# A change to a kernel

A Trainium2 kernel in raw Bass. Each change is traced through the code before it is run; then its result is given, and at the end why.

## The inputs

From the reference program:

~~~python
D_MODEL = 1024
BATCH = 1
SEQ = 512
DEPTH = 2
N_MIXERS = 2
N_RWKV = (DEPTH + 1) // 2
N_CONV = DEPTH // 2
RWKV_HEAD = 64
RWKV_HEADS = D_MODEL // RWKV_HEAD
D_DECAY_LORA = 64
D_AAA_LORA = 64
D_GATE_LORA = 128
N_LERP = 6
LNX_EPS = RWKV_HEAD * 1e-5
CONV_WIDTH = 31
CONV_LN_EPS = 1e-5
N_GROUPS = 4
EXPERTS_PER_GROUP = 8
N_EXPERTS = N_GROUPS * EXPERTS_PER_GROUP
TOP_K = 2
D_EXPERT = D_MODEL // 4
RMS_EPS = 1e-6
kernel_name = "hybrid_rwkv7_conformer_hmoe"
_drawn_inputs = setup_inputs
def setup_inputs(seed: int = 0) -> dict:
    key = jax.random.key(seed)
    ks = iter(jax.random.split(key, 64))
    D, f = D_MODEL, jnp.float32
    def nrm(shape, scale):
        return jax.random.normal(next(ks), shape, f) * scale
    def unif(shape, lo, hi):
        return jax.random.uniform(next(ks), shape, f, lo, hi)
    n_idx = jnp.arange(D, dtype=f) / (D - 1)
    w0_base = -7.0 + 5.0 * n_idx ** 0.9 + 0.5
    inp = {}
    inp["x"] = nrm((BATCH, SEQ, D), 1.0)
    inp["norm1_g"] = 1.0 + nrm((DEPTH, D), 0.02)
    inp["norm2_g"] = 1.0 + nrm((DEPTH, D), 0.02)
    inp["final_g"] = 1.0 + nrm((D,), 0.02)
    R = N_RWKV
    inp["rwkv_mu"] = unif((R, N_LERP, D), 0.0, 1.0)
    inp["rwkv_w_rkv"] = nrm((R, 3, D, D), D ** -0.5)
    inp["rwkv_w0"] = w0_base[None] + nrm((R, D), 0.1)
    inp["rwkv_w1"] = nrm((R, D, D_DECAY_LORA), D ** -0.5)
    inp["rwkv_w2"] = nrm((R, D_DECAY_LORA, D), 0.1 * D_DECAY_LORA ** -0.5)
    inp["rwkv_a0"] = nrm((R, D), 0.1)
    inp["rwkv_a1"] = nrm((R, D, D_AAA_LORA), D ** -0.5)
    inp["rwkv_a2"] = nrm((R, D_AAA_LORA, D), 0.1 * D_AAA_LORA ** -0.5)
    inp["rwkv_g1"] = nrm((R, D, D_GATE_LORA), D ** -0.5)
    inp["rwkv_g2"] = nrm((R, D_GATE_LORA, D), D_GATE_LORA ** -0.5)
    inp["rwkv_k_k"] = 0.85 + nrm((R, D), 0.02)
    inp["rwkv_k_a"] = 1.0 + nrm((R, D), 0.02)
    inp["rwkv_r_k"] = -0.04 + nrm((R, RWKV_HEADS, RWKV_HEAD), 0.02)
    inp["rwkv_ln_g"] = 1.0 + nrm((R, D), 0.02)
    inp["rwkv_ln_b"] = nrm((R, D), 0.02)
    inp["rwkv_w_o"] = nrm((R, D, D), D ** -0.5)
    Cn = N_CONV
    inp["conv_w_pw1"] = nrm((Cn, D, 2 * D), D ** -0.5)
    inp["conv_b_pw1"] = nrm((Cn, 2 * D), 0.02)
    inp["conv_w_dw"] = nrm((Cn, CONV_WIDTH, D), CONV_WIDTH ** -0.5)
    inp["conv_b_dw"] = nrm((Cn, D), 0.02)
    inp["conv_ln_g"] = 1.0 + nrm((Cn, D), 0.02)
    inp["conv_ln_b"] = nrm((Cn, D), 0.02)
    inp["conv_w_pw2"] = nrm((Cn, D, D), D ** -0.5)
    inp["conv_b_pw2"] = nrm((Cn, D), 0.02)
    inp["moe_w_group"] = nrm((DEPTH, D, N_GROUPS), D ** -0.5)
    inp["moe_b_group"] = nrm((DEPTH, N_GROUPS), 0.01)
    inp["moe_w_expert"] = nrm((DEPTH, D, N_EXPERTS), D ** -0.5)
    inp["moe_b_expert"] = nrm((DEPTH, N_EXPERTS), 0.01)
    inp["moe_w_gate"] = nrm((DEPTH, N_EXPERTS, D, D_EXPERT), D ** -0.5)
    inp["moe_w_up"] = nrm((DEPTH, N_EXPERTS, D, D_EXPERT), D ** -0.5)
    inp["moe_w_down"] = nrm((DEPTH, N_EXPERTS, D_EXPERT, D), D_EXPERT ** -0.5)
    return inp
def setup_inputs(seed=0):
    import zlib
    import numpy as np
    out = dict(_drawn_inputs(seed))
    spreads = {}
    factors = {'final_g': 3.004,
     'rwkv_w1': 3.97,
     'rwkv_w2': 3.971,
     'conv_b_pw1': 2.74,
     'conv_ln_b': 2.846,
     'conv_b_pw2': 3.231,
     'moe_b_expert': 2.922}
    for name, (base, spread) in spreads.items():
        noise = np.random.default_rng([zlib.crc32(name.encode()), seed]).standard_normal(out[name].shape)
        drawn = base * np.exp(spread * noise) if base else spread * noise
        out[name] = __import__('jax').numpy.asarray(drawn.astype(out[name].dtype))
    for name, factor in factors.items():
        out[name] = (out[name] * factor).astype(out[name].dtype)
    return out
~~~

## The kernel

This version passes the check below. Parts that the changes do not touch are left out, as marked.

~~~python
import numpy as np
import concourse.bass as bass
from concourse import mybir
from contextlib import ExitStack
D = 1024
T = 512
DEPTH = 2
P = 128
TT = T // P
C = D // P
N_EXP = 32
N_GRP = 4
# ... lines 13 to 23 left out
class Arena:
    def __init__(self, tensor, start=0):
        self.tensor, self.at = tensor, start
    def take(self, *shape, parts=P):
        n = 1
        for s in shape:
            n *= s
        v = self.tensor[0:parts, self.at:self.at + n]
        self.at += n
        assert self.at <= self.tensor.shape[1], (self.at, self.tensor.shape)
        if len(shape) == 2:
            v = v.rearrange("p (a b) -> p a b", b=shape[1])
        if len(shape) == 3:
            v = v.rearrange("p (a b c) -> p a b c", b=shape[1], c=shape[2])
        return v
class Steps:
    def __init__(self, sem, n=0):
        self.sem, self.n = sem, n
# ... lines 42 to 45 left out
class Signal:
    def __init__(self, made, sem, at, per_trip):
        self.made, self.sem, self.at, self.per_trip = made, sem, at, per_trip
    def by(self, trip):
        return self.per_trip * trip + self.at
    def now(self):
        assert self.made[0] % self.per_trip == self.at - 1, self.at
        self.made[0] += 1
        return self.sem
def signals(sem, n):
    made = [0]
    return [Signal(made, sem, i + 1, n) for i in range(n)]
class Turn:
    def __init__(self, sem, before):
        self.sem, self.before = sem, before
    def by(self, n):
        return self.before + n
def bass_hybrid_rwkv7_conformer_hmoe(nc, a, out):
# ... lines 64 to 71 left out
    with ctx:
        def sb(name, shape, dt=fp32):
            return ctx.enter_context(nc.sbuf_tensor(name, shape, dt))
        def sem(name):
            return ctx.enter_context(nc.semaphore(name))
# ... lines 77 to 79 left out
        earlier = sb("earlier", [P, P], bf16)
# ... lines 81 to 89 left out
        TAPS = a["conv_w_dw"].shape[1]
# ... lines 91 to 93 left out
        psum = ctx.enter_context(nc.psum_tensor("psum", [P, 8 * 512], fp32))
        bank = [psum[:, i * 512:(i + 1) * 512] for i in range(8)]
        NORM_BANKS = ((6, 7), (2, 3))
        dump = psum[:, 4 * 512:6 * 512]
# ... lines 98 to 107 left out
        stage_base = top.at
        last_region = big.shape[1] - C * T
# ... lines 110 to 133 left out
        class Moe:
            def __init__(self, layer):
# ... lines 136 to 142 left out
                hn_at = m.at
# ... lines 144 to 148 left out
                hnT_at = m.at
                self.hnT = m.take(C, T)
                self.dead_at_end = m.at
# ... lines 152 to 190 left out
                assert m.at <= last_region, m.at
# ... lines 192 to 233 left out
        def pool_constants():
            st = pool_consts
            def wait():
                nc.gpsimd.wait_ge(const_step, st.n)
            st.done(nc.gpsimd.memset(ones[:], 1.0))
            st.done(nc.gpsimd.memset(half_shift[0:SLOTS, :], -2.0))
            wait()
            st.done(nc.gpsimd.memset(half_shift[SLOTS:P, :], -1.0))
            wait()
# ... lines 243 to 324 left out
        def act_norm(m, act, tile_ready, groups):
            def columns(g):
                for t in range(*groups[g]):
                    act.wait_ge(m.hnT_in_psum.sem, m.hnT_in_psum.by(t + 1))
                    for half in range(2):
                        nc.scalar.copy(m.hnT[:, 4 * half:4 * half + 4, t * P:(t + 1) * P],
                                       bank[NORM_BANKS[t % 2][half]].rearrange("p (c t) -> p c t", t=P)
# ... lines 332 to 402 left out
        def act_moe_norm(m, mixer, act):
# ... lines 404 to 414 left out
            def columns(t):
                act.wait_ge(m.hnT_in_psum.sem, m.hnT_in_psum.by(t + 1))
                for half in range(2):
                    nc.scalar.copy(m.hnT[:, 4 * half:4 * half + 4, t * P:(t + 1) * P],
                                   bank[NORM_BANKS[t % 2][half]].rearrange("p (c t) -> p c t", t=P)
# ... lines 420 to 547 left out
        def dve_tables(m, dve, r):
# ... lines 549 to 558 left out
            for half in range(2):
                p = slice(half * SLOTS, half * SLOTS + SLOTS)
                mine = lambda x: x.rearrange("p (g b) -> p g b", b=2)[:, :, half]
# ... lines 562 to 574 left out
        def pool_moe(m, pool):
            pool.sem_inc(m.z_ready, FREE2)
            pool.sem_inc(m.gate_up_done, FREE2)
            pool.sem_inc(m.down_done, FREE2)
            pool.sem_inc(m.y_ready, FREE2)
            pool.sem_inc(m.zT_ready, FREE1)
            pool.sem_inc(m.xT_ready, FREE1)
            pool.sem_inc(m.y_free, Y_RING)
            pool.sem_inc(m.round_done, 1)
# ... lines 584 to 595 left out
            with pool.Fori(0, rounds) as r:
                pool.wait_ge(m.slot_step, TABLE_STEPS * r + GATHER_TABLE)
                pool.sem_inc(pool_tick)
                def gather(p):
                    if p >= 2:
                        pool.wait_ge(m.xT_in_psum, N_PAIRS * r + p - 1)
                        pool.sem_inc(pool_tick)
# ... lines 603 to 606 left out
                def scatter(e):
                    pool.wait_ge(m.y_ready, N_EXP * r + (FREE2 + e + 1))
                    pool.sem_inc(pool_tick)
# ... lines 610 to 613 left out
                def scattered(e):
                    pool.wait_ge(m.y_stored[e % 2], 16 * (N_EXP // 2) * r + 16 * (e // 2 + 1))
                    pool.sem_inc(m.y_free)
# ... lines 617 to 619 left out
                pool.sem_inc(pool_tick)
# ... lines 621 to 627 left out
                pool.sem_inc(m.round_done, 1)
            return rounds
        def pe_moe(m, pe):
# ... lines 631 to 633 left out
            with pe.Fori(0, rounds) as r:
                def columns(p):
                    pe.wait_ge(m.x_in[p % 2], 16 * (N_PAIRS // 2) * r + 16 * (p // 2 + 1))
                    pe.wait_ge(m.xT_ready, N_PAIRS * r + (FREE1 + p))
                    wide = m.x[p % 2].rearrange("p (f c) -> p c f", c=C)
                    for c in range(C):
                        last = nc.tensor.transpose(bank[c // 4][:, (c % 4) * P:(c % 4 + 1) * P], wide[:, c, :], ident[:])
# ... lines 641 to 645 left out
                def gate_up(e):
# ... lines 647 to 652 left out
                    for c in range(C):
                        if c == C // 2 and e:
                            flip(e - 1)
                        for half in range(2):
                            last = nc.tensor.matmul(
                                o[half * SLOTS:(half + 1) * SLOTS, 0:F_EXP].rearrange("p (u f) -> p u f", u=2),
                                m.xT[e // 2 % 2][:, c, (e % 2) * SLOTS:(e % 2 + 1) * SLOTS],
                                m.up[j][:, :, c, half * P:(half + 1) * P], start=(c == 0), stop=(c == C - 1))
                    last.then_inc(m.gate_up_done, 1)
                def down(e):
# ... lines 663 to 666 left out
                    for k in range(2):
                        for half in range(2):
                            last = nc.tensor.matmul(bank[6 + e % 2][half * SLOTS:(half + 1) * SLOTS, :],
                                                    m.zT[e % 2][:, k, :],
                                                    m.down[j][:, k, half * 512:(half + 1) * 512],
# ... lines 672 to 675 left out
                for e in range(N_EXP):
                    if e == N_EXP - 4:
                        pe.wait_ge(m.slot_step, TABLE_STEPS * r + GATHER_TABLE)
                        pe.sem_inc(pe_tick)
# ... lines 680 to 709 left out
        def dve_moe(m, dve):
            rounds = load_rounds(m, dve)
            with dve.Fori(0, rounds) as r:
                def take_rows(p):
                    dve.wait_ge(m.xT_in_psum, N_PAIRS * r + (p + 1))
                    flat = m.xT[p % 2].rearrange("p c s -> p (c s)")
                    nc.vector.tensor_copy(flat[:, 0:512], bank[0][:])
                    nc.vector.tensor_copy(flat[:, 512:1024], bank[1][:]).then_inc(m.xT_ready, 1)
# ... lines 718 to 746 left out
        CH = 64
        HD = 64
        NCH = T // CH
        CP = NCH // 2
# ... lines 751 to 754 left out
        class Rwkv:
            def __init__(self):
# ... lines 757 to 765 left out
                self.w_g2 = m.take(P)
                self.hid = m.take(2, T)
# ... lines 768 to 771 left out
                self.vsum = m.take(2 * CP)
                hn_at = m.at
# ... lines 774 to 782 left out
                self.eye = m.take(CH)
# ... lines 784 to 787 left out
                tiles = m.at
# ... lines 789 to 796 left out
                (self.sig, self.a, self.cum, self.cprev, self.wc, self.winv, self.kraw, self.rraw, self.kk2, self.at,
                 self.kka, self.km, self.kt, self.rt, self.v) = (f.take(T) for _ in range(15))
                self.wprev, self.rs, self.kkn = self.cprev, self.kk2, self.kk2
                self.bt, self.k2, self.rk = self.kka, self.km, self.sig
                self.g, self.bv = f.take(T), f.take(T)
                (self.ud, self.ld, self.lo_, self.mrb, self.lak, self.mrk, self.lv,
                 self.gi) = (lo.take(2, CP, CH) for _ in range(8))
                dead = Arena(big, hn_at)
                (self.att, self.btt, self.ktt, self.vt) = (dead.take(CP, P) for _ in range(4))
                self.dr, self.x1 = (dead.take(2, CP, 2 * CH) for _ in range(2))
                self.wz = self.dr
                (self.v1, self.u2, self.l2, self.u4, self.v2, self.l4) = (f.take(2, CP, CH) for _ in range(6))
                self.v4, self.l8, self.dt, self.mm, self.mt, self.m2 = (self.v1, self.u2, self.u4, self.l2, self.v2,
# ... lines 810 to 815 stand in the diff
                self.yc = self.dr.rearrange("p h c t -> p (h c t)")[:, 0:T]
                self.y = self.dr.rearrange("p h c t -> p (h c t)")[:, T:2 * T]
                self.ysq = self.gi.rearrange("p b c t -> p (b c t)")
                self.yr = self.x1.rearrange("p h c t -> p (h c t)")[:, T:2 * T]
                self.wo = big[:, C * T:C * T + PAIRS * D].rearrange("p (q d) -> p q d", d=D)
                self.n_params = 2
                (self.squares, self.rstd_step, self.hn_ready, self.hnT_in_psum, self.hnT_ready) = norm_turns(0)
                (self.params_in, self.masks_ready, self.vec_in, self.vec_ready, self.lora_in,
                 self.w_in, self.lora2_in, self.g2_in, self.var_read, self.projected, self.s_ps, self.s_ready, self.pair_done,
                 self.wo_in, self.mix_ps, self.mixed) = (sem("rwkv_" + n) for n in (
                    "params_in masks_ready vec_in "
                    "vec_ready lora_in w_in lora2_in g2_in var_read projected s_ps s_ready pair_done wo_in mix_ps "
                    "mixed").split())
                self.xx_ready, self.lerped = sem("rwkv_xx_ready"), sem("rwkv_lerped")
                (self.hw_in_psum, self.ha_in_psum, self.hg_in_psum) = signals(sem("rwkv_hidden_in_psum"), 3)
                (self.hw_ready, self.ha_ready, self.hg_ready) = signals(sem("rwkv_hidden"), 3)
                (self.w_ps, self.a_ps, self.k_ps, self.r_ps, self.n2_ps, self.v_ps) = signals(sem("rwkv_prepared_tensor"), 6)
                (self.sig_ready, self.a_ready, self.kraw_ready, self.kk2_ready, self.rraw_ready, self.wc_ready,
                 self.winv_ready, self.wprev_ready, self.ln_ready, self.rs_ready, self.v_ready) = signals(sem("rwkv_prepared_scalar"), 11)
                (self.pv_ready, self.cum_ready, self.cprev_ready, self.km_ready, self.k2_ready, self.n2_ready,
# ... lines 836 to 853 stand in the diff
        def pe_wait(pe, s, value):
            pe.wait_ge(s, value)
            pe.sem_inc(pe_tick)
        def pool_rwkv_masks(m, pool):
            st = Steps(const_step, pool_consts.n)
            def step(ins):
                pool.wait_ge(const_step, st.done(ins))
            sel = nc.gpsimd.affine_select
            step(nc.gpsimd.memset(m.keep, 1.0))
            step(nc.gpsimd.memset(m.keep.rearrange("p (c t) -> p c t", t=CH)[:, :, 0:1], 0.0))
            step(nc.gpsimd.memset(m.heads, 0.0))
            step(nc.gpsimd.memset(m.head_mean, 0.0))
            for half in range(2):
                p = slice(half * CH, half * CH + CH)
                step(nc.gpsimd.memset(m.heads[p, half * HD:half * HD + HD], 1.0))
                step(nc.gpsimd.memset(m.head_mean[p, half * HD:half * HD + HD], 1.0 / HD))
# ... lines 870 to 874 left out
                step(sel(out=m.eye[p, :], in_=one, compare_op=ALU.is_equal, fill=0.0, base=0, pattern=[[-1, CH]],
# ... lines 876 to 887 left out
        def sp_rwkv(m, sp):
# ... lines 889 to 910 left out
            def load_g2(q):
                sp.dma_start(m.w_g2, a["rwkv_g2"][i][:, bass.ds(q * P, P)]).then_inc(m.g2_in, 16)
# ... lines 913 to 917 left out
            sp.wait_ge(m.projected, 1)
            load_pair(1)
            sp_conv_vectors(cv, sp)
            for q in range(1, PAIRS - 1):
                sp.wait_ge(m.g_ps.sem, m.g_ps.by(q - 1))
# ... lines 923 to 925 left out
                sp.wait_ge(m.projected, q + 1)
                load_pair(q + 1)
            sp.wait_ge(m.g_ps.sem, m.g_ps.by(PAIRS - 2))
            load_g2(PAIRS - 1)
            sp.wait_ge(m.projected, PAIRS)
            sp.dma_start(m.wo, a["rwkv_w_o"][i].rearrange("(q p) d -> p q d", p=P)).then_inc(m.wo_in, 16)
        LERPED = {n: (at, step) for n, at, step in ((1, 1, 2), (4, 2, 2), (5, 2 * C + 1, 1), (2, 3 * C + 1, 1),
                                                    (0, 4 * C + 1, 1), (3, 5 * C + 1, 1))}
        def lerped(n, c):
            at, step = LERPED[n]
            return at + step * c
# ... lines 937 to 961 left out
        def act_rwkv_hidden(m, act):
            act.wait_ge(m.hw_in_psum.sem, m.hw_in_psum.by(0))
            nc.scalar.activation(m.hid[0:64, 0, :], bank[2][0:64, :], ACT.Tanh).then_inc(m.hw_ready.now(), 1)
            act.wait_ge(m.ha_in_psum.sem, m.ha_in_psum.by(0))
            nc.scalar.copy(m.hid[64:P, 0, :], bank[3][64:P, :]).then_inc(m.ha_ready.now(), 1)
            act_prepare_sigmoids(m, act, 0)
            act.wait_ge(m.hg_in_psum.sem, m.hg_in_psum.by(0))
            nc.scalar.activation(m.hid[:, 1, :], bank[4], ACT.Sigmoid).then_inc(m.hg_ready.now(), 1)
        def units():
            for hd in range(2):
                for cp in range(CP):
                    for par in range(2):
                        yield hd, cp, par
        def quadrants():
            for cp in range(CP):
                for hd, par in ((0, 0), (1, 1), (0, 1), (1, 0)):
                    yield hd, cp, par
        def half(i):
# ... lines 980 to 985 stand in the diff
            pe_wait(pe, m.lora2_in, 32 * q + 32)
            nc.tensor.matmul(bank[0], m.w_lora[0:64, q % 2], m.hid[0:64, 0, :], start=True, stop=True).then_inc(m.w_ps.now(), 1)
            nc.tensor.matmul(bank[1], m.w_lora[64:P, q % 2], m.hid[64:P, 0, :], start=True, stop=True).then_inc(m.a_ps.now(), 1)
        def project(m, n, x, b, c0, c1):
            for c in range(c0, c1):
                last = nc.tensor.matmul(bank[b], m.w[:, n, c, :], x[:, c, :], start=(c == 0), stop=(c == C - 1))
            return last
        def pe_prepare_k(m, pe, q, c0, c1):
            if c0 == 0:
                pe_wait(pe, m.w_in, 48 * q + 48)
                pe_wait(pe, m.sig_ready.sem, m.sig_ready.by(q))
# ... lines 997 to 999 left out
        def pe_prepare_r(m, pe, q, c0, c1):
            if c0 == 0:
                pe_wait(pe, m.a_ready.sem, m.a_ready.by(q))
            last = project(m, 0, m.xr, 1, c0, c1)
            if c1 == C:
                last.then_inc(m.r_ps.now(), 1)
        def pe_prepare_norm(m, pe, q):
            pe_wait(pe, m.kk2_ready.sem, m.kk2_ready.by(q))
            nc.tensor.matmul(bank[0], m.heads, m.kk2, start=True, stop=True).then_inc(m.n2_ps.now(), 1)
        def pe_prepare_v(m, pe, q, c0, c1):
            if c0 == 0:
                pe_wait(pe, m.rraw_ready.sem, m.rraw_ready.by(q))
# ... lines 1012 to 1019 stand in the diff
            nc.scalar.activation(m.sig, bank[0], ACT.Sigmoid, bias=m.pv[:, W0:W0 + 1]).then_inc(m.sig_ready.now(), 1)
            act.wait_ge(m.a_ps.sem, m.a_ps.by(q))
            nc.scalar.activation(m.a, bank[1], ACT.Sigmoid, bias=m.pv[:, A0:A0 + 1]).then_inc(m.a_ready.now(), 1)
        def act_prepare_k(m, act, q):
            act.wait_ge(m.k_ps.sem, m.k_ps.by(q))
            nc.scalar.copy(m.kraw, bank[0]).then_inc(m.kraw_ready.now(), 1)
            nc.scalar.activation(m.kk2, bank[0], ACT.Square, scale=m.pv[:, KK:KK + 1]).then_inc(m.kk2_ready.now(), 1)
        def act_prepare_r(m, act, q):
            act.wait_ge(m.r_ps.sem, m.r_ps.by(q))
            nc.scalar.copy(m.rraw, bank[1]).then_inc(m.rraw_ready.now(), 1)
# ... lines 1030 to 1036 left out
        def act_prepare_norm(m, act, q):
            act.wait_ge(m.n2_ready.sem, m.n2_ready.by(q))
# ... lines 1039 to 1041 left out
        def act_prepare_v(m, act, q):
            act.wait_ge(m.v_ps.sem, m.v_ps.by(q))
            nc.scalar.copy(m.v, bank[1]).then_inc(m.v_ready.now(), 1)
        TTn, STT, TS = nc.vector.tensor_tensor, nc.vector.scalar_tensor_tensor, nc.vector.tensor_scalar
# ... lines 1046 to 1051 left out
        def dve_prepare_decays(m, dve, q):
# ... lines 1053 to 1055 left out
            TTn(m.cprev, m.cum, m.sig, ALU.subtract).then_inc(m.cprev_ready.now(), 1)
        def dve_prepare_k(m, dve, q):
# ... lines 1058 to 1060 left out
            TTn(m.k2, m.kraw, m.km, ALU.mult).then_inc(m.k2_ready.now(), 1)
        def dve_prepare_norm(m, dve, q):
            dve_wait(dve, q, m.n2_ps)
            TS(m.rs, bank[0], 1e-24, None, ALU.max).then_inc(m.n2_ready.now(), 1)
        def dve_prepare_rest(m, dve, q):
            dve_wait(dve, q, m.k2_ready, m.winv_ready)
            TTn(m.kt, m.k2, m.winv, ALU.mult).then_inc(m.kt_ready.now(), 1)
# ... lines 1068 to 1071 left out
            STT(out=m.at, in0=m.kkn, scalar=-1.0, in1=m.wprev, op0=ALU.mult, op1=ALU.mult).then_inc(m.at_ready.now(), 1)
            TTn(m.kka, m.kkn, m.a, ALU.mult).then_inc(m.kka_ready.now(), 1)
            dve_wait(dve, q, m.kka_ready)
            TTn(m.bt, m.kka, m.winv, ALU.mult).then_inc(m.bt_ready.now(), 1)
            dve_wait(dve, q, m.rraw_ready, m.wc_ready)
            TTn(m.rt, m.rraw, m.wc, ALU.mult).then_inc(m.rt_ready.now(), 1)
# ... lines 1078 to 1080 left out
        def pe_moment_var(m, pe, p, b):
            pe_wait(pe, m.ysq_ready.sem, m.ysq_ready.by(p))
            nc.tensor.matmul(bank[b], m.head_mean, m.ysq, start=True, stop=True).then_inc(m.var_ps.now(), 1)
        def pe_rwkv_pair(m, pe, q, more, before):
            nq, p = q + 1, q - 1
            def wait(*results):
                for s in results:
                    pe_wait(pe, s.sem, s.by(q))
# ... lines 1089 to 1091 left out
            def flip(src, b, done):
                for i in range(CP):
                    last = nc.tensor.transpose(bank[b][:, i * P:(i + 1) * P], src[:, i * P:(i + 1) * P], ident[:])
                last.then_inc(done.now(), 1)
            wait(m.rk_ready)
            flip(m.at, 3, m.att_ps)
            flip(m.bt, 4, m.btt_ps)
            flip(m.kt, 5, m.ktt_ps)
            wait(m.v_ready)
            flip(m.v, 2, m.vt_ps)
            if before:
                pe_wait(pe, m.y_ready.sem, m.y_ready.by(p))
            nc.tensor.matmul(bank[7], m.heads, m.rk, start=True, stop=True).then_inc(m.bonus_ps.now(), 1)
            if more:
                pe_prepare_low_rank(m, pe, nq)
# ... lines 1107 to 1113 stand in the diff
                return last
            wait(m.vt_ready, m.att_ready)
            product(m.bt, m.at, 2, 0)
            product(m.bt, m.rt, 2, 256).then_inc(m.ub_ps.now(), 1)
            wait(m.btt_ready, m.ktt_ready)
            product(m.kt, m.at, 4, 0)
            product(m.kt, m.rt, 4, 256).then_inc(m.lk_ps.now(), 1)
            wait(m.bv_ready)
            if before:
                pe_wait(pe, m.var_read, q)
# ... lines 1124 to 1138 stand in the diff
            blocks(mat(m.ld), mat(m.ud), 2).then_inc(m.u2_ps.now(), 1)
# ... lines 1140 to 1160 stand in the diff
                mix_first(1, 2, 3)
            wait(m.l8_ready, m.v4_ready)
            blocks(mat(m.l8), mat(m.v4), 4).then_inc(m.dt_ps.now(), 1)
            if more:
# ... lines 1165 to 1194 stand in the diff
                nc.tensor.matmul(bank[2 + par][half(hd), cp * CH:(cp + 1) * CH], m.wz[half(par), hd, cp, 0:CH],
                                 m.mrb[half(par), hd, cp, :], start=True, stop=True)
            for hd, cp, par in quadrants():
                last = nc.tensor.matmul(bank[2 + par][half(hd), 256 + cp * CH:256 + (cp + 1) * CH],
                                        m.wz[half(par), hd, cp, 0:CH], m.btt[half(par), cp, hd * HD:(hd + 1) * HD],
                                        start=True, stop=True)
            last.then_inc(m.rg_ps.now(), 1)
            def add_to(b, lhs, rhs, first):
                for hd, cp, par in quadrants():
                    last = nc.tensor.matmul(bank[b + par][half(hd), cp * CH:(cp + 1) * CH], lhs(hd, cp, par),
                                            rhs(hd, cp, par), start=(first and cp == 0), stop=False, skip_group_check=True)
                return last
            def z_of(hd, cp, par):
                return m.wz[half(par), hd, cp, CH:2 * CH]
            add_to(4, tok(m.btt), z_of, True)
            add_to(4, tok(m.ktt), tok(m.vt), False)
# ... lines 1211 to 1220 stand in the diff
                cp, par = c // 2, c % 2
                pe_wait(pe, m.s_ready, NCH * q + c + 1)
                if c + 1 < NCH:
                    for hd in range(2):
                        last = nc.tensor.matmul(bank[4 + par][half(hd), cp * CH:(cp + 1) * CH],
                                                m.gi[half(hd), par, cp, :], m.st[half(hd), c, :], start=False, stop=True,
                                                skip_group_check=True)
                    last.then_inc(m.s_ps, 1)
                for hd in range(2):
                    last = nc.tensor.matmul(bank[6 + par][half(hd), cp * CH:(cp + 1) * CH], m.st[half(hd), c, :],
# ... lines 1231 to 1243 stand in the diff
            nc.scalar.activation(m.ysq, m.y, ACT.Square).then_inc(m.ysq_ready.now(), 1)
        def act_moment_rstd(m, act, p):
            act.wait_ge(m.var_read, p + 1)
            nc.scalar.activation(m.yr, m.yr, ACT.Ln).then_inc(m.yln_ready.now(), 1)
            act.wait_ge(m.yln_ready.sem, m.yln_ready.by(p))
            nc.scalar.activation(m.yr, m.yr, ACT.Exp, scale=-0.5).then_inc(m.yrstd.now(), 1)
        def act_rwkv_pair(m, act, q, more, before):
            nq, p = q + 1, q - 1
            def take(s, dst, src, done):
                act.wait_ge(s.sem, s.by(q))
                nc.scalar.copy(dst, src).then_inc(done.now(), 1)
            if before:
                act_moment_square(m, act, p)
            take(m.att_ps, flat(m.att), bank[3], m.att_ready)
            take(m.btt_ps, flat(m.btt), bank[4], m.btt_ready)
            take(m.ktt_ps, flat(m.ktt), bank[5], m.ktt_ready)
            if before:
                act_moment_rstd(m, act, p)
            if more:
                act_prepare_sigmoids(m, act, nq)
# ... lines 1264 to 1276 stand in the diff
                act_prepare_norm(m, act, nq)
            take(m.g_ps, m.g, bank[0], m.g_ready)
            for c in range(NCH - 1):
                cp, par = c // 2, c % 2
                act.wait_ge(m.s_ps, (NCH - 1) * q + c + 1)
                nc.scalar.activation(m.st[:, c + 1, :], bank[4 + par][:, cp * CH:(cp + 1) * CH], ACT.Copy,
                                     scale=m.wend[:, c:c + 1]).then_inc(m.s_ready, 1)
            if more:
                act_prepare_v(m, act, nq)
            act.wait_ge(m.y_ps.sem, m.y_ps.by(q))
            nc.scalar.copy(m.y.rearrange("p (c b t) -> p b c t", b=2, t=CH),
                           two_banks(6, 0, 256).rearrange("p b (c t) -> p b c t", t=CH)).then_inc(m.y_ready.now(), 1)
            if not more:
# ... lines 1290 to 1294 left out
        def dve_moment_out(m, dve, p):
            dve_wait(dve, p, m.yrstd)
            TTn(m.yc, m.y, m.yr, ALU.mult).then_inc(m.yn1_ready.now(), 1)
# ... lines 1298 to 1301 left out
            TTn(m.yg[:, bass.ds(p, 1), :].rearrange("p o t -> p (o t)"), m.yc, m.c1, ALU.add).then_inc(m.pair_done, 1)
        def dve_rwkv_pair(m, dve, q, more, before):
            nq, p = q + 1, q - 1
            def w(*results):
                dve_wait(dve, q, *results)
# ... lines 1307 to 1311 left out
            w(m.vt_ps)
            values = bank[2].rearrange("p (u i) -> p u i", i=HD)
            nc.vector.tensor_reduce(m.vsum, values, AX.X, ALU.add).then_inc(m.vsum_ready.now(), 1)
            w(m.vsum_ready)
            STT(out=m.vt.rearrange("p c (h i) -> p (c h) i", i=HD), in0=m.vsum.unsqueeze(2).broadcast_to([P, 2 * CP, HD]),
                scalar=-1.0 / HD, in1=values, op0=ALU.mult, op1=ALU.add).then_inc(m.vt_ready.now(), 1)
            w(m.bonus_ps, m.v_ready)
            TTn(m.bv, bank[7], m.v, ALU.mult).then_inc(m.bv_ready.now(), 1)
            if more:
                dve_prepare_vectors(m, dve, nq)
            if before:
# ... lines 1323 to 1330 stand in the diff
            w(m.lk_ps)
            TTn(m.lak, four(two_banks(4, 0, 256)), mask(m.upper), ALU.mult)
            TTn(m.mrk, four(two_banks(4, 256, 256)), mask(m.upper_incl), ALU.mult).then_inc(m.masked_lk.now(), 1)
            w(m.l_ps)
            lb = four(two_banks(6, 0, 256))
            TTn(m.ld, lb, mask(m.l_in), ALU.mult)
            TTn(m.lo_, lb, mask(m.l_out), ALU.mult).then_inc(m.masked_l.now(), 1)
            w(m.ud_ready)
# ... lines 1339 to 1360 stand in the diff
            TTn(flat(m.wz), psum[:, 6 * 512:8 * 512], flat(m.x1), ALU.add).then_inc(m.wz_ready.now(), 1)
            w(m.rg_ps, m.wz_ready)
            TTn(m.gi, four(two_banks(2, 256, 256)), mask(m.eye), ALU.add).then_inc(m.gi_ready.now(), 1)
            TTn(m.rh, four(two_banks(2, 0, 256)), m.rt.rearrange("p (c b t) -> p b c t", b=2, t=CH),
                ALU.add).then_inc(m.rh_ready.now(), 1)
            nc.vector.memset(m.st[:, 0, :], 0.0).then_inc(m.s_ready, 1)
            if more:
                w(m.rh_ready)
                dve_prepare_rest(m, dve, nq)
            nc.vector.tensor_copy(m.pt, m.vec[:, LNG:LNB + 1, bass.ds(q, 1)].rearrange("p n o -> p (n o)")
                                  ).then_inc(m.pt_ready.now(), 1)
            w(m.pt_ready, m.g_ready, m.bv_ready)
            STT(out=m.c1, in0=m.bv, scalar=m.pt[:, 1:2], in1=m.g, op0=ALU.add, op1=ALU.mult).then_inc(m.c1_ready.now(), 1)
            w(m.c1_ready)
            if not more:
# ... lines 1376 to 1381 left out
        def pe_mix_out(m, pe, src, wts, src_ready, after, begun=0):
# ... lines 1383 to 1400 left out
        def dve_mix(m, dve, t):
            dve.wait_ge(m.mix_ps, t + 1)
            b = 4 * (t % 2)
            nc.vector.tensor_tensor(h[:, t, :], psum[:, b * 512:(b + 2) * 512], h[:, t, :], ALU.add).then_inc(m.mixed, 1)
# ... lines 1405 to 1410 left out
        def pe_rwkv(m, pe):
            pe_norm(m, pe)
            pe_rwkv_hidden(m, pe)
            pe.wait_ge(m.masks_ready, 1)
            pe.wait_ge(m.ha_ready.sem, m.ha_ready.by(0))
            pe_prepare_low_rank(m, pe, 0)
            for c in range(C):
                pe.wait_ge(m.lerped, lerped(2, c))
                pe_prepare_k(m, pe, 0, c, c + 1)
            for c in range(C):
                pe.wait_ge(m.lerped, lerped(0, c))
                pe_prepare_r(m, pe, 0, c, c + 1)
            pe_prepare_norm(m, pe, 0)
# ... lines 1424 to 1429 stand in the diff
            pe_rwkv_pair(m, pe, PAIRS - 1, False, True)
            pe_mix_out(m, pe, m.yg, [m.wo[:, c] for c in range(C)], m.pair_done, moe[0], begun=PAIRS - 1)
        def act_rwkv(m, act):
            act_norm(m, act, lambda t: act.wait_ge(h_in[t], 16), ALL_TILES)
            act_rwkv_hidden(m, act)
            act_prepare_k(m, act, 0)
            act_prepare_r(m, act, 0)
            act_prepare_decays(m, act, 0)
            act_prepare_norm(m, act, 0)
            act_prepare_v(m, act, 0)
# ... lines 1440 to 1474 left out
        POOL_TAPS = 12
        DVE_TAPS = TAPS - POOL_TAPS
# ... lines 1477 to 1481 left out
        class Conv:
            def __init__(self):
# ... lines 1484 to 1489 left out
                m.at = max(m.at, stage_base)
# ... lines 1491 to 1497 left out
                assert m.at <= moe[0].dead_at_end
# ... lines 1499 to 1504 left out
                assert m.at <= last_region
# ... lines 1506 to 1541 left out
        def pool_conv(m, pool, memory_free):
# ... lines 1543 to 1546 left out
            for q in range(C):
# ... lines 1548 to 1558 left out
                pool.sem_inc(m.pooled_ready, 1)
# ... lines 1560 to 1586 left out
        def act_conv(m, act, tile_ready):
# ... lines 1588 to 1598 left out
            for q in range(C):
                b = q % 2
                act.wait_ge(m.gated, q + 1)
                for k in range(POOL_TAPS):
                    if k == SIGMOID_AT and q + 1 < C:
                        sigmoid(q + 1)
                    n, at = POOL_TAPS * q + k, DVE_TAPS + k
                    if n >= 4:
                        act.wait_ge(m.pool_tap, tap_pooled((n - 4) // POOL_TAPS, (n - 4) % POOL_TAPS))
                    nc.scalar.activation(m.product[n % 4], m.u[b][:, at:at + T], ACT.Copy,
                                         scale=m.taps[:, q, at:at + 1]).then_inc(m.product_ready, 1)
# ... lines 1610 to 1768 left out
def kernel(**inputs):
# ... lines 1770 to 1775 left out
    for name in _INS:
        v = _np.ascontiguousarray(inputs[name])
        arrays[f"in_{name}_dram"] = v
        args[name] = nc.dram_tensor(f"in_{name}_dram", v.shape, _mybir.dt.from_np(v.dtype), kind="ExternalInput").ap()
# ... lines 1780 to 1783 left out
~~~

## The check

Each version is built for the chip and then run in the instruction-level simulator with its race detector on. The run must end, and the outputs must be finite and agree with the reference within bounds. A version can fail by a data race, a semaphore race, a deadlock, NaN or inf, wrong values, a read of memory that it has not written, or a refusal by the build. The simulator fills memory that was never written with NaN and refuses most reads of bytes that still belong to an earlier tile.

## Change 1, to the kernel above

~~~diff
--- before.py
+++ after.py
@@ -810,6 +810,8 @@
                                                                         self.l4)
                 self.rh = self.x1.rearrange("p h c t -> p (h c t)")[:, 0:T].rearrange(
                     "p (b c t) -> p b c t", b=2, t=CH)
+                self.l2p = self.mmp = self.gi
+                self.l4p = self.ud
                 self.st = f.take(NCH, HD)
                 self.c1 = f.take(T)
                 assert f.at <= yg_at
@@ -836,18 +838,19 @@
                  self.kt_ready, self.kkn_ready, self.at_ready, self.kka_ready, self.bt_ready, self.rt_ready,
                  self.rk_ready) = signals(sem("rwkv_prepared_vector"), 13)
                 (self.att_ps, self.btt_ps, self.ktt_ps, self.vt_ps, self.bonus_ps, self.ub_ps, self.lk_ps,
-                 self.l_ps, self.u2_ps, self.l2_ps, self.u4_ps, self.v2_ps, self.l4_ps, self.lv_ps, self.v4_ps,
-                 self.l8_ps, self.dt_ps, self.mm_ps, self.mt_ps, self.dr_ps, self.m2_ps, self.x1_ps, self.wz_ps,
-                 self.rg_ps, self.z_ps, self.g_ps, self.y_ps) = signals(sem("rwkv_tensor_results"), 27)
+                 self.l_ps, self.u2_ps, self.l2_ps, self.l4_ps, self.v2_ps, self.lv_ps,
+                 self.l8_ps, self.dt_ps, self.mm_ps, self.dr_ps, self.m2_ps, self.x1_ps, self.wz_ps, self.g_ps,
+                 self.rg_ps, self.z_ps, self.y_ps) = signals(sem("rwkv_tensor_results"), 24)
                 (self.var_ps,) = signals(sem("rwkv_moments_in_psum"), 1)
-                (self.att_ready, self.btt_ready, self.ktt_ready, self.l2_ready, self.u4_ready,
-                 self.l4_ready, self.lv_ready, self.l8_ready, self.mm_ready, self.dr_ready, self.m2_ready,
+                (self.att_ready, self.btt_ready, self.ktt_ready, self.l2_ready, self.l4_ready,
+                 self.u4_ready, self.lv_ready, self.l8_ready, self.mm_ready, self.dr_ready, self.m2_ready,
                  self.g_ready, self.y_ready) = signals(sem("rwkv_scalar_results"), 13)
                 (self.ysq_ready, self.yln_ready, self.yrstd) = signals(sem("rwkv_moments_scalar"), 3)
                 (self.wend_ready, self.bv_ready, self.ud_ready, self.masked_ub, self.masked_lk, self.masked_l,
-                 self.v1_ready, self.u2_ready, self.v2_ready, self.v4_ready, self.dt_ready, self.mt_ready,
+                 self.v1_ready, self.u2_ready, self.l2_plus, self.v2_ready, self.v4_ready, self.dt_ready, self.mt_ready,
+                 self.mm_plus,
                  self.x1_ready, self.wz_ready, self.gi_ready, self.rh_ready, self.pt_ready,
-                 self.c1_ready) = signals(sem("rwkv_vector_results"), 18)
+                 self.c1_ready) = signals(sem("rwkv_vector_results"), 20)
                 (self.yn1_ready, self.yn2_ready) = signals(sem("rwkv_normed_vector"), 2)
                 (self.vsum_ready, self.vt_ready) = signals(sem("rwkv_centred_values"), 2)
         rw = Rwkv()
@@ -980,6 +983,8 @@
             return slice(64 * i, 64 * i + 64)
         def two_banks(i, lo_, n):
             return psum[:, i * 512:(i + 2) * 512].rearrange("p (b n) -> p b n", b=2)[:, :, lo_:lo_ + n]
+        def four(x):
+            return x.rearrange("p b (c t) -> p b c t", t=CH)
         def flat(x):
             return x.rearrange("p a b c -> p (a b c)") if len(x.shape) == 4 else x.rearrange("p a b -> p (a b)")
         def pe_prepare_low_rank(m, pe, q):
@@ -1012,8 +1017,9 @@
             last = project(m, 2, m.xv, 1, c0, c1)
             if c1 == C:
                 last.then_inc(m.v_ps.now(), 1)
-                pe_wait(pe, m.v_ps.sem, m.v_ps.by(q))
-                pe.sem_inc(m.projected)
+        def pe_projected(m, pe, q):
+            pe_wait(pe, m.v_ps.sem, m.v_ps.by(q))
+            pe.sem_inc(m.projected)
         def act_prepare_sigmoids(m, act, q):
             act.wait_ge(m.pv_ready.sem, m.pv_ready.by(q))
             act.wait_ge(m.w_ps.sem, m.w_ps.by(q))
@@ -1107,7 +1113,7 @@
             if before:
                 pe_moment_var(m, pe, p, 6)
             def product(lhs, rhs, b, lo_):
-                for hd, cp, par in units():
+                for hd, cp, par in quadrants():
                     c = slice((2 * cp + par) * CH, (2 * cp + par + 1) * CH)
                     last = nc.tensor.matmul(bank[b + hd][half(par), lo_ + cp * CH:lo_ + (cp + 1) * CH],
                                             lhs[half(hd), c], rhs[half(hd), c], start=True, stop=True)
@@ -1124,15 +1130,25 @@
             product(m.at, m.bt, 6, 0).then_inc(m.l_ps.now(), 1)
             if more:
                 pe_prepare_k(m, pe, nq, 0, 4)
-            def blocks(lhs, rhs, b, n=CH, lo_=0):
+            def blocks(lhs, rhs, b):
                 for hd, cp, par in units():
-                    o = bank[b] if n == CH else bank[b + hd]
-                    at = (hd * CP + cp) * CH if n == CH else cp * 2 * CH + lo_
-                    w = rhs(hd, cp, par)
-                    last = nc.tensor.matmul(o[half(par), at:at + w.shape[1]], lhs(hd, cp, par), w, start=True, stop=True)
+                    at = (hd * CP + cp) * CH
+                    last = nc.tensor.matmul(bank[b][half(par), at:at + CH], lhs(hd, cp, par), rhs(hd, cp, par),
+                                            start=True, stop=True)
+                return last
+            def crossing(lhs, rhs, b, lo_, wide, crossed):
+                for cp in range(CP):
+                    for hd in range(2):
+                        for par in range(2):
+                            w = rhs(hd, cp, par)
+                            at = cp * wide + lo_
+                            last = nc.tensor.matmul(bank[b + hd][half(par ^ (hd & crossed)), at:at + w.shape[1]],
+                                                    lhs(hd, cp, par), w, start=True, stop=True)
                 return last
             def mat(x):
                 return lambda hd, cp, par: x[half(par), hd, cp, :]
+            def swapped(x):
+                return lambda hd, cp, par: x[half(par ^ hd), hd, cp, :]
             def tok(x):
                 return lambda hd, cp, par: x[half(par), cp, hd * HD:(hd + 1) * HD]
             wait(m.masked_l)
@@ -1140,21 +1156,21 @@
             blocks(mat(m.ud), mat(m.ld), 3).then_inc(m.l2_ps.now(), 1)
             if more:
                 pe_prepare_k(m, pe, nq, 4, C)
-            wait(m.l2_ready, m.u2_ready, m.v1_ready)
-            blocks(mat(m.l2), mat(m.u2), 4).then_inc(m.u4_ps.now(), 1)
-            blocks(mat(m.l2), mat(m.v1), 5).then_inc(m.v2_ps.now(), 1)
-            blocks(mat(m.u2), mat(m.l2), 6).then_inc(m.l4_ps.now(), 1)
-            blocks(mat(m.lak), tok(m.vt), 7).then_inc(m.lv_ps.now(), 1)
+            wait(m.l2_ready, m.u2_ready)
+            crossing(mat(m.l2), mat(m.u2), 4, 0, CH, 1)
+            crossing(mat(m.u2), mat(m.l2), 4, 256, CH, 1).then_inc(m.l4_ps.now(), 1)
+            wait(m.l2_plus, m.v1_ready)
+            crossing(mat(m.l2p), mat(m.v1), 6, 0, CH, 1).then_inc(m.v2_ps.now(), 1)
+            blocks(mat(m.lak), tok(m.vt), 2).then_inc(m.lv_ps.now(), 1)
             if more:
                 pe_prepare_r(m, pe, nq, 0, 2)
             else:
                 pe.wait_ge(m.pair_done, PAIRS - 1)
                 pe.wait_ge(m.wo_in, 16)
                 mix_first(1, 0, 2)
-            wait(m.l4_ready, m.v2_ready)
-            blocks(mat(m.l4), mat(m.v2), 2).then_inc(m.v4_ps.now(), 1)
-            wait(m.u4_ready)
-            blocks(mat(m.u4), mat(m.l4), 3).then_inc(m.l8_ps.now(), 1)
+            wait(m.u4_ready, m.v2_ready)
+            crossing(swapped(m.l4p), swapped(m.v2), 6, 0, CH, 0)
+            crossing(swapped(m.u4), swapped(m.l4), 6, 256, CH, 0).then_inc(m.l8_ps.now(), 1)
             if more:
                 pe_prepare_r(m, pe, nq, 2, 4)
             else:
@@ -1165,30 +1181,33 @@
                 pe_prepare_r(m, pe, nq, 4, 6)
             else:
                 mix_first(1, 3, 4)
-            wait(m.dt_ready)
-            blocks(mat(m.lo_), mat(m.dt), 5).then_inc(m.mm_ps.now(), 1)
-            blocks(mat(m.dt), mat(m.lo_), 6).then_inc(m.mt_ps.now(), 1)
-            wait(m.lv_ready)
-            blocks(mat(m.dt), tok(m.att), 2, n=2 * CH)
-            blocks(mat(m.dt), mat(m.lv), 2, n=2 * CH, lo_=CH).then_inc(m.dr_ps.now(), 1)
-            wait(m.mm_ready, m.mt_ready)
-            blocks(mat(m.mt), mat(m.mm), 7).then_inc(m.m2_ps.now(), 1)
-            if more:
-                pe_prepare_r(m, pe, nq, 6, C)
+            wait(m.dt_ready, m.lv_ready)
+            crossing(mat(m.dt), mat(m.lo_), 2, 0, CH, 1)
+            crossing(mat(m.lo_), mat(m.dt), 2, 256, CH, 1).then_inc(m.mm_ps.now(), 1)
+            crossing(mat(m.dt), tok(m.att), 6, 0, 2 * CH, 1)
+            crossing(mat(m.dt), mat(m.lv), 6, CH, 2 * CH, 1).then_inc(m.dr_ps.now(), 1)
+            if more:
+                pe_prepare_r(m, pe, nq, 6, C - 1)
             else:
                 mix_first(1, 4, 5)
+            wait(m.mm_ready, m.mm_plus)
+            crossing(swapped(m.mt), swapped(m.mm), 2, 0, CH, 0).then_inc(m.m2_ps.now(), 1)
+            if more:
+                pe_prepare_r(m, pe, nq, C - 1, C)
             wait(m.dr_ready)
-            blocks(mat(m.mm), mat(m.dr), 4, n=2 * CH).then_inc(m.x1_ps.now(), 1)
+            crossing(swapped(m.mmp), swapped(m.dr), 4, 0, 2 * CH, 0).then_inc(m.x1_ps.now(), 1)
             if more:
                 pe_prepare_norm(m, pe, nq)
-                pe_prepare_v(m, pe, nq, 0, 2)
+                pe_prepare_v(m, pe, nq, 0, 1)
             else:
                 mix_first(1, 5, 6)
             wait(m.m2_ready, m.x1_ready)
-            blocks(mat(m.m2), mat(m.x1), 6, n=2 * CH).then_inc(m.wz_ps.now(), 1)
-            if more:
-                pe_prepare_v(m, pe, nq, 2, 4)
-            else:
+            crossing(mat(m.m2), mat(m.x1), 6, 0, 2 * CH, 0).then_inc(m.wz_ps.now(), 1)
+            if more:
+                pe_wait(pe, m.n2_ready.sem, m.n2_ready.by(nq))
+            pe_wait(pe, m.g2_in, 16 * q + 16)
+            nc.tensor.matmul(bank[0], m.w_g2, m.hid[:, 1, :], start=True, stop=True).then_inc(m.g_ps.now(), 1)
+            if not more:
                 mix_first(1, 6, PAIRS - 1)
             wait(m.wz_ready)
             for hd, cp, par in quadrants():
@@ -1211,10 +1230,6 @@
             add_to(6, z_of, mat(m.mrb), True)
             last = add_to(6, tok(m.vt), mat(m.mrk), False)
             last.then_inc(m.z_ps.now(), 1)
-            if more:
-                pe_wait(pe, m.n2_ready.sem, m.n2_ready.by(nq))
-            pe_wait(pe, m.g2_in, 16 * q + 16)
-            nc.tensor.matmul(bank[0], m.w_g2, m.hid[:, 1, :], start=True, stop=True).then_inc(m.g_ps.now(), 1)
             wait(m.gi_ready, m.rh_ready)
             wait(m.z_ps)
             for c in range(NCH):
@@ -1231,13 +1246,15 @@
                                             m.rh[half(hd), par, cp, :], start=False, stop=True, skip_group_check=True)
                 if c == NCH - 1:
                     last.then_inc(m.y_ps.now(), 1)
-                if more and c < 4:
-                    pe_prepare_v(m, pe, nq, 4 + c, 5 + c)
+                if more and c + 1 < C:
+                    pe_prepare_v(m, pe, nq, c + 1, c + 2)
                 if not more and c == 0:
                     wait(m.g_ready)
                 if not more and c < PAIRS - 1:
                     mix_first(0, c, c + 1)
-            if not more:
+            if more:
+                pe_projected(m, pe, nq)
+            else:
                 pe_moment_var(m, pe, q, 3)
         def act_moment_square(m, act, p):
             act.wait_ge(m.y_ready.sem, m.y_ready.by(p))
@@ -1264,13 +1281,13 @@
             take(m.l2_ps, flat(m.l2), bank[3], m.l2_ready)
             if more:
                 act_prepare_k(m, act, nq)
-            take(m.u4_ps, flat(m.u4), bank[4], m.u4_ready)
-            take(m.l4_ps, flat(m.l4), bank[6], m.l4_ready)
-            take(m.lv_ps, flat(m.lv), bank[7], m.lv_ready)
-            take(m.l8_ps, flat(m.l8), bank[3], m.l8_ready)
-            take(m.mm_ps, flat(m.mm), bank[5], m.mm_ready)
-            take(m.dr_ps, flat(m.dr), psum[:, 2 * 512:4 * 512], m.dr_ready)
-            take(m.m2_ps, flat(m.m2), bank[7], m.m2_ready)
+            take(m.l4_ps, m.l4, four(two_banks(4, 256, 256)), m.l4_ready)
+            take(m.l4_ps, m.u4, four(two_banks(4, 0, 256)), m.u4_ready)
+            take(m.lv_ps, flat(m.lv), bank[2], m.lv_ready)
+            take(m.l8_ps, m.l8, four(two_banks(6, 256, 256)), m.l8_ready)
+            take(m.mm_ps, m.mm, four(two_banks(2, 256, 256)), m.mm_ready)
+            take(m.dr_ps, flat(m.dr), psum[:, 6 * 512:8 * 512], m.dr_ready)
+            take(m.m2_ps, m.m2, four(two_banks(2, 0, 256)), m.m2_ready)
             if more:
                 act_prepare_r(m, act, nq)
                 act_prepare_decays(m, act, nq)
@@ -1323,8 +1340,6 @@
                 dve_moment_var(m, dve, p, 6)
             def mask(x):
                 return x.unsqueeze(1).unsqueeze(1).broadcast_to([P, 2, CP, CH])
-            def four(x):
-                return x.rearrange("p b (c t) -> p b c t", t=CH)
             w(m.ub_ps)
             TTn(m.ud, four(two_banks(2, 0, 256)), mask(m.u_in), ALU.mult).then_inc(m.ud_ready.now(), 1)
             TTn(m.mrb, four(two_banks(2, 256, 256)), mask(m.upper_incl), ALU.mult).then_inc(m.masked_ub.now(), 1)
@@ -1339,22 +1354,27 @@
             TTn(m.v1, m.ud, mask(m.eye), ALU.add).then_inc(m.v1_ready.now(), 1)
             w(m.u2_ps)
             nc.vector.tensor_copy(flat(m.u2), bank[2]).then_inc(m.u2_ready.now(), 1)
+            w(m.l2_ps)
+            TTn(m.l2p, bank[3].rearrange("p (h c t) -> p h c t", h=2, t=CH), mask(m.eye), ALU.add).then_inc(m.l2_plus.now(), 1)
             if more:
                 dve_prepare_decays(m, dve, nq)
             if before:
                 dve_moment_out(m, dve, p)
-            w(m.v1_ready, m.v2_ps)
-            TTn(flat(m.v2), bank[5], flat(m.v1), ALU.add).then_inc(m.v2_ready.now(), 1)
-            w(m.v2_ready, m.v4_ps)
-            TTn(flat(m.v4), bank[2], flat(m.v2), ALU.add).then_inc(m.v4_ready.now(), 1)
+            w(m.v1_ready, m.l4_ps)
+            TTn(m.l4p, four(two_banks(4, 256, 256)), mask(m.eye), ALU.add)
+            w(m.v2_ps)
+            nc.vector.tensor_copy(m.v2, four(two_banks(6, 0, 256))).then_inc(m.v2_ready.now(), 1)
+            w(m.l8_ps)
+            nc.vector.tensor_copy(m.v4, four(two_banks(6, 0, 256))).then_inc(m.v4_ready.now(), 1)
             if more:
                 dve_prepare_k(m, dve, nq)
             w(m.v4_ready, m.dt_ps)
             TTn(flat(m.dt), bank[4], flat(m.v4), ALU.add).then_inc(m.dt_ready.now(), 1)
-            w(m.mt_ps)
-            nc.vector.tensor_copy(flat(m.mt), bank[6]).then_inc(m.mt_ready.now(), 1)
-            w(m.x1_ps, m.dr_ready)
-            TTn(flat(m.x1), psum[:, 4 * 512:6 * 512], flat(m.dr), ALU.add).then_inc(m.x1_ready.now(), 1)
+            w(m.mm_ps)
+            nc.vector.tensor_copy(m.mt, four(two_banks(2, 0, 256))).then_inc(m.mt_ready.now(), 1)
+            TTn(m.mmp, four(two_banks(2, 256, 256)), mask(m.eye), ALU.add).then_inc(m.mm_plus.now(), 1)
+            w(m.x1_ps)
+            nc.vector.tensor_copy(flat(m.x1), psum[:, 4 * 512:6 * 512]).then_inc(m.x1_ready.now(), 1)
             if more:
                 dve_prepare_norm(m, dve, nq)
             w(m.wz_ps, m.x1_ready)
@@ -1424,6 +1444,7 @@
             for c in range(C):
                 pe.wait_ge(m.lerped, lerped(3, c))
                 pe_prepare_v(m, pe, 0, c, c + 1)
+            pe_projected(m, pe, 0)
             pe_rwkv_pair(m, pe, 0, True, False)
             for q in range(1, PAIRS - 1):
                 pe_rwkv_pair(m, pe, q, True, True)
~~~

### Trace

1. The hunks in order.
- Aliases `l2p`, `mmp` on `gi`, and `l4p` on `ud`.
- Signal lists: tensor 27 to 24, scalar 13 reordered, vector 18 to 20.
- `four` moves to an outer scope.
- `pe_projected` is split from `pe_prepare_v`.
- `product` iterates `quadrants()`.
- `blocks` is simplified; `crossing` and `swapped` are added.
- The doubling chain moves to bank pairs 4/5, 6/7, 2/3, with `lv` in bank 2.
- `g` (bank 0) moves ahead of `wz_ready`; V projection is spread over the state loop.
- ACT and DVE evacuations follow; `pe_projected(m, pe, 0)` enters the prologue.

2. Do the signal orders match issue? `now()` asserts `made % per_trip == at - 1`. PE issues att, btt, ktt, vt, bonus, ub, lk, l, u2, l2, l4, v2, lv, l8, dt, mm, dr, m2, x1, wz, g, rg, z, y: 24, in list order. ACT issues att, btt, ktt, l2, l4, u4, lv, l8, mm, dr, m2, g, y: 13. DVE's printed part runs v1, u2, l2_plus, v2, v4, dt, mt, mm_plus, x1, wz, gi, rh, pt, c1, matching the list's tail after six leading signals: 20. No assertion fires.

3. Is the half-swapping consistent? With `crossed=1`, unit (hd, par) goes to `half(par ^ hd)` in bank b+hd. For hd=1, par=0 it lands in partitions 64-127. `swapped` reads `x[half(par ^ hd), hd, cp]`, the same half, for both operands, so contraction partitions agree. With `crossed=0` the result returns to `half(par)`. Crossed: u4, l4, v2, mt, mm, dr. Swapped reads: l4p, v2, u4, l4, mt, mm, mmp, dr. Plain again: v4, l8, m2, x1. `blocks(mat(m.l8), mat(m.v4), 4)` and `crossing(mat(m.m2), mat(m.x1), ...)` read plain data. Consistent.

4. Does the identity folding keep the algebra? Old v2 was l2.T@v1 + v1; `l2p` is l2 plus `eye`, giving the same. v4 with `l4p`, and x1 with `mmp`, likewise. `eye` is built per half with CH columns, so a crossed half meets the same identity. The dt and wz additions remain. Columns: u4 at 0, l4 at 256; mt at 0 (`dt`, `lo_`), mm at 256. The ACT and DVE readers use those same ranges. dr uses `cp * 128` plus 0 or 64, which is the flat `[2, CP, 2*CH]` layout. Values agree.

5. Can row tiles collide in a PSUM bank? The Trainium skill's PSUM page says unordered TensorE writes from different row tiles of one tiling mode into one bank and quadrant raise an error. In `crossing(..., 1)`, bank b+1 quadrants 64-127 come from rows 0-63 and 0-63 from rows 64-127. For the swapped form, hd=1, par=0 reads rows 64-127 and writes 0-63: the same map. `product` gives bank b+hd only rows `half(hd)`. For `wz`, bank 7 returns to the straight map, but `dr_ready` was waited on first, so the crossed writes are done. No pair clashes.

6. Is `gi` free for `l2p`? It also holds `ysq` of pair p, read by `pe_moment_var(m, pe, p, 6)`. DVE calls `dve_moment_var(m, dve, p, 6)` earlier in its stream; its body is left out. Independently, PE issues that read before `l2_ps`, on which DVE now waits, and matmuls complete in order. The previous state loop's reads of `gi` are earlier still. `mmp` waits on `mm_ps`, after `v2_ps`, so the `l2p` read is finished. The final `gi` waits on `rg_ps`, after `x1_ps`. Free each time.

7. Is `ud` free for `l4p`? The matmul reads of `ud` end by `l2_ps`; v1 reads it on DVE with `v1_ready` waited on. The write waits on `l4_ps`. It has no increment, but the following `tensor_copy` to v2 does; the skill gives VectorE as strict FIFO, with a start normally held until the prior pipe empties, but warns that unheld instructions can start earlier. FIFO alone is therefore weaker than completion. Here a further `w(m.v2_ps)` stands between the two. It does not name l4p. Both write on one engine in order, and the kept pair `TTn(m.ld...)`, `TTn(m.lo_...)...masked_l` uses the same last-increment form in the passing code, which shows the check accepts that form. Possible only as a detector quirk.

8. Other aliases: v4=v1, l8=u2, dt=u4, mm=l2, mt=v2, m2=l4.
- v4 is written after `l8_ps`; v1's reader ended at `v2_ps`.
- l8 overwrites u2 after `l8_ps`; its reads ended at `l4_ps`.
- dt overwrites u4 after `dt_ps`, later than `l8_ps`.
- mm and mt are written after `mm_ps`; m2 after `m2_ps`.

Every prior reader is earlier in PE order.

9. PSUM reuse by PE.
- Banks 4/5: lk is read before `masked_l`. dt follows `l8_ready, v4_ready`, which come after u4, l4 and l4p on their engines. x1 follows `mm_plus`, later than dt.
- Banks 6/7: v4 and l8 follow `v2_ready`; dr follows `l8_ready, v4_ready`; wz follows `dr_ready`.
- Banks 2/3: lv follows `u2_ready`; mt/mm follow `lv_ready` and `l2_plus`; m2 follows `mm_ready, mm_plus`; rg follows `m2_ready`.

Readers of a first half also wait for the second half's signal, so PE is not writing a bank under a reader.

10. Do ACT and DVE read one bank together? After `l2_ps`, ACT copies bank 3 and DVE forms `l2p` from bank 3. After `l4_ps` both read banks 4/5; after `l8_ps`, 6/7; after `mm_ps`, 2/3. Nothing orders these reads. The skill's PSUM page says reads against reads by two engines on one bank and quadrant raise `PSUM_COLLISION` on silicon. The check runs in the simulator with a race detector. Two reads are not a memory race in the usual sense, but a bank conflict is counted under B. Whether the simulator flags read against read is not shown. This stays open as the main risk.

11. Bank 0 and `g`. PE waits `n2_ready.by(nq)`, so DVE has read n2. ACT runs `act_prepare_norm`, then takes g. Bank 0's next write is the following pair's low rank (in the last pair, its own `g`), after `y_ready` of this pair, later than g on ACT. In the last pair `mix_first(0, ...)` follows `wait(m.g_ready)`. The old `m.g` was read by c1 before DVE entered this pair, and by `dve_moment_out` in this pair ahead of `x1_ready`, on which PE waits before g.

12. V chunks and deadlock. Chunk 0 follows n2; c=0..6 issue chunks 1..7; `v_ps` fires at c=6. ACT finishes its state copies c=0..6 before `act_prepare_v`; PE at c=6 needs only the copy c=5. At c=7 PE needs copy 6, already ahead of `act_prepare_v`. R chunks are 0-2, 2-4, 4-6, 6-7, 7-8, the last after m2 and before x1; ACT takes m2 then r, and `pe_prepare_v` waits `rraw_ready`. `projected` still rises once per pair, after `v_ps`, prologue included. No cycle.

13. Legality. Each new TTn has one PSUM and one SBUF input. Mixed `lo` and `f` operands already occur in `blocks(mat(m.lo_), mat(m.dt), 5)`. Output spans are at most 128 columns inside one bank.

14. The values, waits, signals and reuse close. The riskiest new access is the unordered pair of reads by ACT and DVE in step 10. PE's next write there is closed by `wait(m.mm_ready, m.mm_plus)` and its counterparts, leaving only reads together, where no byte changes. The forecast is a pass, with a bank conflict as the main alternative.

Verdict before the run: it passes the check (chance of passing: 67 in 100).

### Result

The version failed with a data race.

~~~text
PsumBankConflict: PSUM bank conflict (core 0): Activation READ(psum) and the earlier DVE READ(psum) both use PSUM bank 3, partitions 0-31, and nothing orders them: the earlier instruction is DVE instruction #86 and engine Activation is only synchronized with DVE instructions through #83.
Prior Instruction I-4234 : DVE TensorTensor wait:S[rwkv_tensor_results]>=10 out=[dt.float32@big_set+3584:[[43980, 128], [1, 512]]] in=[dt.float32@psum_set+1536:[[4096, 128], [1, 512]], dt.float32@big_set+25938:[[43980, 128], [0, 2], [0, 4], [1, 64]]] op=AluOpType.add  update:S[rwkv_vector_results]++1
Current Instruction I-2405 : ACT TensorCopy wait:S[rwkv_tensor_results]>=10 out=[dt.float32@big_set+36114:[[43980, 128], [1, 512]]] in=[dt.float32@psum_set+1536:[[4096, 128], [1, 512]]]  update:S[rwkv_scalar_results]++1
~~~

## Trying a fix

Step 10 found it: after `l2_ps` (count 10), DVE #86 forms `l2p` from bank 3 while ACT's I-2405 copies it to `l2`; Activation knows DVE only through #83. The same pairs in 4/5, 6/7 and 2/3 need an order, supplied by DVE waiting on ACT's last copy.

~~~diff
--- before.py
+++ after.py
@@ -1355,5 +1355,5 @@
             w(m.u2_ps)
             nc.vector.tensor_copy(flat(m.u2), bank[2]).then_inc(m.u2_ready.now(), 1)
-            w(m.l2_ps)
+            w(m.l2_ps, m.l2_ready)
             TTn(m.l2p, bank[3].rearrange("p (h c t) -> p h c t", h=2, t=CH), mask(m.eye), ALU.add).then_inc(m.l2_plus.now(), 1)
             if more:
@@ -1361,9 +1361,9 @@
             if before:
                 dve_moment_out(m, dve, p)
-            w(m.v1_ready, m.l4_ps)
+            w(m.v1_ready, m.l4_ps, m.u4_ready)
             TTn(m.l4p, four(two_banks(4, 256, 256)), mask(m.eye), ALU.add)
             w(m.v2_ps)
             nc.vector.tensor_copy(m.v2, four(two_banks(6, 0, 256))).then_inc(m.v2_ready.now(), 1)
-            w(m.l8_ps)
+            w(m.l8_ps, m.l8_ready)
             nc.vector.tensor_copy(m.v4, four(two_banks(6, 0, 256))).then_inc(m.v4_ready.now(), 1)
             if more:
@@ -1371,5 +1371,5 @@
             w(m.v4_ready, m.dt_ps)
             TTn(flat(m.dt), bank[4], flat(m.v4), ALU.add).then_inc(m.dt_ready.now(), 1)
-            w(m.mm_ps)
+            w(m.mm_ps, m.mm_ready)
             nc.vector.tensor_copy(m.mt, four(two_banks(2, 0, 256))).then_inc(m.mt_ready.now(), 1)
             TTn(m.mmp, four(two_banks(2, 256, 256)), mask(m.eye), ALU.add).then_inc(m.mm_plus.now(), 1)
~~~

Each DVE read now follows ACT's completed read of the same banks; `u4_ready` covers both the `l4` and `u4` copies. ACT reaches these signals through tensor results that do not need the waiting DVE instruction, so no cycle appears. No signal is added and the counts stay 24, 13 and 20. The remaining risk is a later conflict or alias race that the first stop hid, perhaps in a left-out line. Chance of passing: 80 in 100.

The patched version passed the check.

The run confirms that the four added waits cure the fault and pass the check; the patched version was not run on a chip. No wait was tested alone: the message proves only the `l2` pair. What is given up is overlap: the five DVE reads behind these waits, for `l2p`, `l4p`, `v4`, `mt` and `mmp`, now follow ACT's copies. Adding `eye` to the SBUF copies `m.l2`, `m.l4` and `m.mm` would be another place to mend three of the reads.

## Why change 1 failed

The deciding rule: two engines may not use one PSUM bank in the same 32-partition quadrant unordered, reads included, whichever columns they touch. It comes from the message and from the Trainium skill's PSUM page. Before the change only ACT read the bank in question on `l2_ps`; DVE's copy on `u2_ps` read bank 2.

A chip would be harmed when the reads overlap: the page measured ScalarE-read against VectorE-read raising `PSUM_COLLISION`, mostly with wrong data.

The trace in hindsight. Step 10 found the exact pair and cited the page that covers reads against reads. It then left the matter open with "Two reads are not a memory race in the usual sense", assuming that the checker might ignore them. The check lists a data race, and the result counts this bank conflict as one. With no edge between the two printed reads, the fault could be settled from the code.

Step 14 is false where it says "only reads together, where no byte changes". The cited page says that colliding readers mostly get wrong data.

Step 7 doubted `l4p`, which has no increment of its own. The patched version keeps that form and passes, so the check accepts it: PE's wait on `v2_ready` names a later DVE instruction.

To carry over. When a change makes a second engine read or write a PSUM bank that another engine uses in the same quadrant, treat read against read as a bank conflict too, and look for a wait, or a chain of waits, that orders the two.
